# A change to a kernel

A Trainium2 kernel in raw Bass. Each change is traced through the code before it is run; then its result is given, and at the end why.

## The inputs

From the reference program:

~~~python
D_MODEL = 2048
BATCH = 1
SEQ = 256
DEPTH = 1
D_CONV = D_MODEL // 2
CONV_WIDTH = 3
N_HEADS = 16
N_KV_HEADS = 4
HEAD_DIM = 64
D_ATTN = N_HEADS * HEAD_DIM
D_KV = N_KV_HEADS * HEAD_DIM
WINDOW = 128
BLOCK = 128
ROPE_THETA = 10000.0
N_BRANCH = 2
D_FF = 5632
EPS = 1e-6
SPLIT_SIZES = (D_CONV, D_CONV, D_CONV, D_ATTN, D_KV, D_KV, D_MODEL, D_MODEL)
SPLIT_POINTS = tuple(int(p) for p in np.cumsum(SPLIT_SIZES)[:-1])
D_IN_PROJ = int(sum(SPLIT_SIZES))
D_MIX = D_MODEL
CONV_CH = D_MIX // 2
N_Q_HEADS = (D_MIX - CONV_CH) // HEAD_DIM
N_KV_HEADS_2 = 2
GQA_GROUP = N_Q_HEADS // N_KV_HEADS_2
ATTN_CH = N_Q_HEADS * HEAD_DIM
KV_CH = N_KV_HEADS_2 * HEAD_DIM
IN_COLS = 2 * CONV_CH + ATTN_CH + 2 * KV_CH
CONV_K = 31
ROT_DIM = HEAD_DIM // 4
ROPE_THETA_2 = 500000.0
N_KEYS = 128
N_EXPERTS = N_KEYS * N_KEYS
PEER_HEADS = 8
PEER_KEY_DIM = 256
PEER_HALF = PEER_KEY_DIM // 2
PEER_TOPK = 16
PEER_CHUNK = 128
_drawn_inputs = setup_inputs
def setup_inputs(seed=0):
    out = dict(first_inputs(seed))
    for name, value in second_inputs(seed + 1).items():
        if name != "x":
            out[name + "_2"] = value
    return out
def setup_inputs(seed=0):
    import zlib
    import numpy as np
    out = dict(_drawn_inputs(seed))
    spreads = {}
    factors = {'b_gate': 4.656,
     'sink_logits': 8.0,
     'norm1_g_2': 2.89,
     'conv_ln_g_2': 13.504,
     'conv_ln_b_2': 13.058,
     'q_norm_g_2': 7.602,
     'k_norm_g_2': 8.0,
     'attn_sinks_2': 164.902,
     'conv_dw_b_2': 6.001,
     'norm2_g_2': 5.788}
    for name, (base, spread) in spreads.items():
        noise = np.random.default_rng([zlib.crc32(name.encode()), seed]).standard_normal(out[name].shape)
        drawn = base * np.exp(spread * noise) if base else spread * noise
        out[name] = __import__('jax').numpy.asarray(drawn.astype(out[name].dtype))
    for name, factor in factors.items():
        out[name] = (out[name] * factor).astype(out[name].dtype)
    return out
~~~

## The kernel

This version passes the check below. Parts that the changes do not touch are left out, as marked.

~~~python
from contextlib import ExitStack
import numpy as np
import concourse.bass as bass
from concourse import mybir
F32 = mybir.dt.float32
F32R = mybir.dt.float32r
BF16 = mybir.dt.bfloat16
I32 = mybir.dt.int32
U32 = mybir.dt.uint32
ALU = mybir.AluOpType
ACT = mybir.ActivationFunctionType
AX = mybir.AxisListType
D = 2048
S = 256
EPS = 1e-6
NRAW = 5
NHI = 4
LOOK = 3
CONSTS = {}
PARAMS = {}
def _columns(table, sizes):
    at = 0
# ... lines 23 to 30 left out
def constants():
    c = np.zeros((128, N_CONST), np.float32)
    def put(name, a):
        at, n = CONSTS[name]
# ... lines 35 to 49 left out
class Engine:
# ... lines 51 to 63 left out
    def do(self, fn, *marks):
        self.wait(*marks)
        self.n += 1
        self.queue.append(lambda e: fn(e).then_inc(self.sem, 1))
        return (self.sem, self.n)
    def dma(self, fn, landing, *marks):
        self.wait(*marks)
        landing[1] += 16
        self.queue.append(lambda e: fn(e).then_inc(landing[0], 16))
# ... lines 73 to 80 left out
def _program(nc, a, out, ctx):
    def sem(name):
        return ctx.enter_context(nc.semaphore(name))
    PE, DV, AC, PO, SP = [Engine(sem("s_" + n)) for n in ("pe", "dve", "act", "pool", "sp")]
    base = [16640]
    def at(name, shape, dt=F32, offset=None):
# ... lines 87 to 100 left out
    RES = at("RES", [128, 2, D])
    UN = at("UN", [128, 2, D])
    gb_at = base[0]
    GB = at("GB", [128, D])
# ... lines 105 to 107 left out
    XX = at("XX", [128, 16, 2, S], F32R)
    XH, XL = XX[:, :, 0, :], XX[:, :, 1, :]
    STAGE = at("STAGE", [128, 16, S], offset=base[0])
    FH = at("FH", [128, 16, S], F32R)
    UF = at("UF", [128, 16, S], offset=base[0])
# ... lines 113 to 115 left out
        return at(name, shape, dt, offset=arena + where)
    K = 1024
# ... lines 118 to 134 left out
    HP = over("HP", [128, 8, 286], 27 * K)
    SG = over("SG", [128, 4, S], 36 * K)
# ... lines 137 to 152 left out
    BP = at("BP", [128, 2, S], offset=const_at + 4 * CONSTS["mask2"][0])
    TAB = at("TAB", [128, 2, S], BF16, offset=mask1_at)
    KEYS2 = at("KEYS2", [128, 128, 2], BF16, offset=mask1_at + K)
    PS = ctx.enter_context(nc.psum_tensor("PS", [128, 4096], F32))
# ... lines 157 to 161 left out
    def par(name, i, n=1):
        o, _ = PARAMS[name]
        return PAR[:, o + i:o + i + n]
    ident = const("ident")
# ... lines 166 to 169 left out
    l_ident, l_const, l_par, l_small, l_gb, l_gb1, l_bi, l_gb2, l_keys, l_out = [landing("l_" + n) for n in (
        "ident", "const", "par", "small", "gb", "gb1", "bi", "gb2", "keys", "out")]
# ... lines 172 to 185 left out
    def add_units(name, groups, width=512):
        w = a[name]
        for g in groups:
            for u in range(w.shape[1]):
                units.append((w[g, u], w.shape[3]))
    add_units("w_in", [6, 7, 8, 2, 4, 0, 3, 5, 1, 9, 10, 11, 12])
    add_units("w_out_a", range(4))
    for g in range(4):
        add_units("w_in", [13 + g])
        add_units("w_o_attn", [g])
    add_units("w_mix_out", range(4))
    thirds = [range(0, 4), range(4, 8), range(8, 11)]
    for th in thirds:
        for q in th:
            add_units("ffn_w_up", [2 * q, 2 * q + 1, 22 + 2 * q, 23 + 2 * q])
# ... lines 201 to 210 stand in the diff
    add_units("peer_w_q", range(4))
    order = [("up", 0), ("up", 1), ("up", 2), ("down", 1), ("down", 0), ("down", 2)]
    order += [(d, c) for c in range(3, 8) for d in ("up", "down")]
    for way, c in order:
        if way == "up":
            if c < 3:
                add_units("peer_ut", range(4 * c, 4 * c + 4))
            else:
                add_units("peer_ut_rest", range(8 * (c - 3), 8 * (c - 3) + 8))
            continue
        for g in range(4):
            units.extend((a["peer_v"][g, 8 * c + u], 1024) for u in range(8))
    landed, hi_done, lo_done, mm_done = [], [], [], []
    def prepare(n):
        while len(hi_done) <= min(n, len(units) - 1):
            i = len(hi_done)
            while len(landed) <= min(i + NRAW - 1, len(units) - 1):
                j = len(landed)
                free = [hi_done[j - NRAW], lo_done[j - NRAW]] if j >= NRAW else None
                src, w = units[j]
                landed.append(SP.dma(lambda e, j=j, src=src, w=w: e.dma_start(RAW[:, j % NRAW, 0:w], src),
                                     l_raw[j % NRAW], free))
# ... lines 233 to 235 left out
            hi_done.append(AC.do(lambda e, raw=raw, hi=hi: e.activation(hi, raw, ACT.Copy), landed[i], used))
            lo_done.append(DV.do(lambda e, raw=raw, hi=hi, lo=lo: e.tensor_tensor(
                lo, raw, hi.bitcast(F32), ALU.subtract), hi_done[i], landed[i], used))
    background = []
    beside = []
# ... lines 241 to 250 left out
    def step():
        advance(evacuations)
        advance(beside)
        owed[0] += rate[0]
        while owed[0] >= 1:
            owed[0] -= 1
            advance(background)
    def pause(n):
        for _ in range(n):
            yield
# ... lines 261 to 278 left out
    acc_free = [None, None]
    def product(by_token, nk, xh, xl, ready, k0=0, width=512):
        pair = groups[0] % 2
        groups[0] += 1
        banks = [bank(2 * pair), bank(2 * pair + 1)]
        for u in range(nk // 2):
            if u == 3:
                settle()
            i = len(mm_done)
            prepare(i + LOOK)
            hi = HI[:, i % NHI, 0:2 * width].rearrange("p (k n) -> p k n", k=2)
            lo = LO[:, i % NHI, 0:2 * width].rearrange("p (k n) -> p k n", k=2)
            first, last = u == 0, u == nk // 2 - 1
            def fn(e, u=u, hi=hi, lo=lo, first=first, last=last):
                if by_token:
                    for t in range(2):
                        o = banks[t][:, 0:width]
                        for k in range(2):
                            x, y = (z[:, k0 + 2 * u + k, 128 * t:128 * t + 128] for z in (xh, xl))
                            f, l = first and k == 0, last and k == 1
                            e.matmul(o, x, hi[:, k, :], start=f, stop=False, skip_group_check=True)
                            e.matmul(o, x, lo[:, k, :], start=False, stop=False, skip_group_check=True)
                            m = e.matmul(o, y, hi[:, k, :], start=False, stop=l, skip_group_check=True)
                    return m
                for c in range(width // 128):
                    o = banks[c // 2][:, 256 * (c % 2):256 * (c % 2) + 256]
                    for k in range(2):
                        x, y = (z[:, k0 + 2 * u + k, :] for z in (xh, xl))
                        h, w = (z[:, k, 128 * c:128 * c + 128] for z in (hi, lo))
                        f, l = first and k == 0 and c % 2 == 0, last and k == 1 and c % 2 == 1
                        e.matmul(o, h, x, start=f, stop=False, skip_group_check=True)
                        e.matmul(o, h, y, start=False, stop=False, skip_group_check=True)
                        m = e.matmul(o, w, x, start=False, stop=l, skip_group_check=True)
                return m
            mm_done.append(PE.do(fn, hi_done[i], lo_done[i], acc_free[pair] if first else None,
                                 ready(k0 + 2 * u + 1)))
            step()
        return pair, banks, mm_done[-1]
    sum_free = {}
    def product_both(ready, dst, rest, free):
        pair = groups[0] % 2
        groups[0] += 1
        halves = PS[:, 1024 * pair:1024 * pair + 1024].rearrange("p (c h s) -> p c h s", c=2, h=2)
        for u in range(4):
# ... lines 323 to 328 left out
            def fn(e, u=u, hi=hi, lo=lo):
                for c in range(2):
                    o = bank(2 * pair + c)
                    w = slice(128 * c, 128 * c + 128)
                    for k in range(4):
                        e.matmul(o, hi[:, k, w], XX[:, 4 * u + k, :, :].rearrange("p h s -> p (h s)"),
                                 start=u == 0 and k == 0, stop=False, skip_group_check=True)
                    for k in range(4):
                        m = e.matmul(o[:, 0:S], lo[:, k, w], XH[:, 4 * u + k, :], start=False, stop=u == 3 and k == 3,
                                     skip_group_check=True)
                return m
# ... lines 340 to 344 left out
        acc_free[pair] = sum_free[id(rest)] = m_sum = DV.do(lambda e: e.tensor_tensor(
            dst, halves[:, :, 0, :], rest[:], ALU.add), m, m_rest, free())
# ... lines 347 to 349 left out
    t_free = [None] * 4
    held = set()
    def spare():
        while t_next[0] % 4 in held:
            t_next[0] += 1
        i = t_next[0] % 4
        t_next[0] += 1
        return i, bank(4 + i), t_free[i]
    def spare_two():
        t_next[0] += t_next[0] % 2
        (i, _, fr), (i2, _, fr2) = spare(), spare()
# ... lines 361 to 381 left out
    def scale_of_both(m):
        ss, v, y1, y2, y = (SM[:, 232 + at:232 + at + n] for at, n in ((0, 4), (4, 2), (6, 2), (8, 2), (10, 2)))
        parts = SM[:, 0:32].rearrange("p (k x) -> p k x", k=2)[:, :, 0:8].rearrange("p k (t g) -> p k t g", t=2)
        m = DV.do(lambda e: e.tensor_reduce(ss.rearrange("p (k t) -> p k t", k=2), parts, AX.X, ALU.add), m)
        m1 = m = rstd(ss[:, 0:2], 1.0 / D, v, y1, m)
        for _ in range(2):
            m = DV.do(lambda e: e.tensor_tensor(ss[:, 2:4], ss[:, 2:4], y1, ALU.mult), m)
        m = rstd(ss[:, 2:4], 1.0 / D, v, y2, m)
        return y1, m1, (y, DV.do(lambda e: e.tensor_tensor(y, y1, y2, ALU.mult), m))
    def scale_of(parts, m):
        ss, v, y = SM[:, 8:10], SM[:, 10:12], SM[:, 12:14]
        if parts > 1:
            m = DV.do(lambda e: e.tensor_reduce(ss, SSQ[:, :, 0:parts], AX.X, ALU.add), m)
# ... lines 395 to 397 left out
    def scaled(dst, y, gb, q, t, *m):
        c = slice(512 * q, 512 * q + 512)
        return DV.do(lambda e: e.scalar_tensor_tensor(out=dst[:, t, c], in0=RES[:, t, c], scalar=y[:, t:t + 1],
                                                      in1=gb[:, c], op0=ALU.mult, op1=ALU.mult), *m)
    def normed(scale_and_mark, gb, m_g, free, m_id=None):
        y, m_y = scale_and_mark
        m_un, marks, reads = {}, [], []
        def scale(q):
            for t in range(2):
                m_un[q, t] = scaled(UN, y, gb, q, t, m_y, m_g)
        scale(0)
        for q in range(4):
            if q < 3:
                scale(q + 1)
            got = []
            for t in range(2):
                i, b, fr = spare()
                def fn(e, q=q, t=t, b=b):
                    for j in range(4):
                        c = 128 * (4 * q + j)
                        m = e.transpose(b[:, 128 * j:128 * j + 128], UN[:, t, c:c + 128], ident)
                    return m
                m = PE.do(fn, m_un[q, t], fr, m_id or m_const)
                src = b.rearrange("p (k s) -> p k s", k=4)
                h, l = (z[:, 4 * q:4 * q + 4, 128 * t:128 * t + 128] for z in (XH, XL))
                mh = AC.do(lambda e, h=h, src=src: e.activation(h, src, ACT.Copy), m, free)
                ml = DV.do(lambda e, h=h, l=l, src=src: e.tensor_tensor(l, src, h.bitcast(F32), ALU.subtract), mh)
                t_free[i] = [mh, ml]
                got += [mh, ml]
                reads.append(m)
            marks.append(got)
        return (lambda k: marks[k // 4]), m_un[3, 1], reads[-1]
    def split(dh, dl, src, *m):
        mh = AC.do(lambda e: e.activation(dh, src, ACT.Copy), *m)
        ml = DV.do(lambda e: e.tensor_tensor(dl, src, dh.bitcast(F32), ALU.subtract), mh, *m)
# ... lines 433 to 439 stand in the diff
            for g in range(2):
                i, b, fr = spare()
                def fn(e, t=t, g=g, b=b):
                    for j in range(4):
                        c = 128 * (4 * g + j)
                        m = e.transpose(b[:, 128 * j:128 * j + 128], q_tok[:, t, c:c + 128], ident)
                    return m
                m = PE.do(fn, fr, m_in)
                d = qt_[:, 4 * g:4 * g + 4, 128 * t:128 * t + 128]
                t_free[i] = AC.do(lambda e, b=b, d=d: e.activation(
                    d, b.rearrange("p (k s) -> p k s", k=4), ACT.Copy, scale=0.125), m)
                m_q.append(t_free[i])
                yield
            i, b, fr = spare()
            def fn(e, t=t, b=b):
                for j in range(nkv):
                    m = e.transpose(b[:, 128 * j:128 * j + 128], k_tok[:, t, j, :], ident)
                return m
            m_turn = PE.do(fn, fr, m_in)
            d = kt_[:, 0:nkv, 128 * t:128 * t + 128]
            t_free[i] = DV.do(lambda e, b=b, d=d: e.tensor_copy(
                d, b[:, 0:128 * nkv].rearrange("p (k s) -> p k s", k=nkv)), m_turn)
            m_k.append(t_free[i])
            yield
        s4 = sc.rearrange("p (h r) k -> p h r k", r=2)
        stats = [[SM[:, at + 16 * j:at + 16 * j + 16] for j in range(5)] for at in (32, 112)]
        turned = [res_box.get("sc_free")] * 4
        pt_read = [None, None]
        m_mx = [[], []]
        m_ng, m_es, m_sum, m_rd, m_div = [None] * 2, [None] * 2, [None] * 4, [None] * 4, [None] * 4
# ... lines 470 to 492 stand in the diff
            m = DV.do(lambda e: e.tensor_tensor(mx, mx, sink, ALU.max), m_mx[qt], m_small)
            m_ng[qt] = DV.do(lambda e: e.tensor_scalar(ng, mx, -1.0, None, ALU.mult), m)
            m = DV.do(lambda e: e.tensor_tensor(es, sink, mx, ALU.subtract), m)
            m_es[qt] = AC.do(lambda e: e.activation(es, es, ACT.Exp), m)
# ... lines 497 to 515 stand in the diff
                        m = e.transpose(b[:, 128 * j:128 * j + 128], sc[:, 4 * g + j, 128 * kb:128 * kb + 128], ident)
                    return m
                turned[g] = m = PE.do(fn, fr, m_div[g])
                d = pt[:, kb, 4 * g:4 * g + 4, :]
                src = b.rearrange("p (k s) -> p k s", k=4)
                if kb:
                    t_free[i] = AC.do(lambda e, d=d, src=src: e.activation(d, src, ACT.Copy), m, pt_read[g // 2], m_k)
                else:
                    t_free[i] = DV.do(lambda e, d=d, src=src: e.tensor_copy(d, src), m, pt_read[g // 2])
                got.append(t_free[i])
            m_t[g] = got
        def values(qt, half):
            i, b, fr = spare()
            def fn(e):
                for h0 in range(4 * half, 4 * half + 4, per):
# ... lines 531 to 540 stand in the diff
            t_free[i] = sp = split(h, l, b.rearrange("p (k s) -> p k s", k=4), m, res_box.get("dst_free"))
            return sp
        for g in range(4):
            score(0, g)
            yield
        done = [[], []]
        for qt in range(2):
            against_sink(qt)
            yield
            exponent(qt, 0)
            yield
            exponent(qt, 1)
            yield
            divide(qt, 0)
            yield
            for g in range(4):
                if g < 2:
                    exponent(qt, g + 2)
                    yield
                if g < 3:
                    divide(qt, g + 1)
                    yield
                turn_over(qt, g)
                yield
                if qt == 0:
                    score(1, g)
                    yield
                if g % 2:
                    done[qt] += values(qt, g // 2)
                    yield
            res_box[qt] = done[qt]
            res_box["sc_free"] = turned[3]
        res_box["pt_read"] = pt_read[1]
# ... lines 574 to 576 left out
    x_ready, m_un, m_un_read = normed(scale_of(1, m_ssq[0]), GB, m_gb, None, m_ident)
    m_gb_read = m_un
    un = UN[:].rearrange("p t d -> p (t d)")
    q_tok = un[:, 0:2048].rearrange("p (t c) -> p t c", t=2)
    k_tok = un[:, 2048:3072].rearrange("p (t k c) -> p t k c", t=2, k=4)
    turn = un[:, 3072:3584]
    cosv, sinv = (const(n).rearrange("p (t c) -> p t c", t=2) for n in ("cos", "sin"))
    m_rope = []
    def rope(dst, src, t, nh, m):
        c = cosv[:, t, :].unsqueeze(1).to_broadcast([128, nh, 64])
        s = sinv[:, t, :].unsqueeze(1)
        w = turn[:, 0:64 * nh].rearrange("p (h d) -> p h d", d=64)
        before = m_rope[-1] if m_rope else None
        m1 = DV.do(lambda e: e.tensor_tensor(dst, src, c, ALU.mult), m, m_un_read, m_const)
        m2 = DV.do(lambda e: e.tensor_tensor(w[:, :, 0:32], src[:, :, 32:64],
                                             s[:, :, 0:32].to_broadcast([128, nh, 32]), ALU.mult), before)
        m3 = DV.do(lambda e: e.tensor_tensor(w[:, :, 32:64], src[:, :, 0:32],
                                             s[:, :, 32:64].to_broadcast([128, nh, 32]), ALU.mult), before)
        m_rope.append(DV.do(lambda e: e.tensor_tensor(dst, dst, w, ALU.add), m1, m2, m3))
        return m3, m_rope[-1]
    for g in range(2):
        pair, banks, m = product(True, 16, XH, XL, x_ready)
        free = []
        for t in range(2):
            r, _ = rope(q_tok[:, t, 512 * g:512 * g + 512].rearrange("p (h d) -> p h d", d=64),
                        banks[t].rearrange("p (h d) -> p h d", d=64), t, 8, m)
            free.append(r)
        acc_free[pair] = free
    pair, banks, m = product(True, 16, XH, XL, x_ready)
    free = []
    for t in range(2):
        r, w = rope(k_tok[:, t, :, 0:64], banks[t][:, 0:256].rearrange("p (h d) -> p h d", d=64), t, 4, m)
        m_rope.append(DV.do(lambda e, t=t: e.tensor_copy(k_tok[:, t, :, 64:128], k_tok[:, t, :, 0:64]), w))
        free += [r, AC.do(lambda e, t=t, b=banks[t]: e.activation(V1[:, t, :], b[:, 256:512], ACT.Copy), m, r)]
    acc_free[pair] = free
    box1 = {"sc_free": m_un}
# ... lines 613 to 619 stand in the diff
        ma = DV.do(lambda e: e.scalar_tensor_tensor(out=dst[:, 1:S], in0=src[:, 0:S - 1], scalar=par(w, 3 * c),
                                                    in1=dst[:, 1:S], op0=ALU.mult, op1=ALU.add), m)
        return DV.do(lambda e: e.scalar_tensor_tensor(out=dst[:, 0:S - 1], in0=src[:, 1:S], scalar=par(w, 3 * c + 2),
                                                      in1=dst[:, 0:S - 1], op0=ALU.mult, op1=ALU.add), ma)
    y_conv = []
    m_y = m_gb_read
    for half in range(2):
        pair, banks, m = product(False, 16, XH, XL, x_ready)
        acc_free[pair] = m_ct = [AC.do(lambda e, i=i, b=banks[i]: e.activation(CT[:, 2 * i:2 * i + 2, :], two(b),
                                                                              ACT.Copy), m, m_y) for i in range(2)]
        pair, banks, m = product(False, 16, XH, XL, x_ready)
        acc_free[pair] = m_pr = [DV.do(lambda e, i=i, b=banks[i]: e.tensor_tensor(
            PR[:, 2 * i:2 * i + 2, :], two(b), CT[:, 2 * i:2 * i + 2, :], ALU.mult), m, m_ct, m_y) for i in range(2)]
        m_cv = []
        for c in range(4):
            ct = 4 * half + c
            m1 = AC.do(lambda e, c=c, ct=ct: e.activation(CT[:, c, :], PR[:, c, :], ACT.Copy,
                                                          scale=par("cw1", 3 * ct + 1)), m_pr, m_par)
            m_cv.append(taps(CT[:, c, :], PR[:, c, :], "cw1", ct, m1))
        pair, banks, m = product(False, 16, XH, XL, x_ready)
        acc_free[pair] = m_b = [DV.do(lambda e, i=i, b=banks[i]: e.tensor_tensor(
            CT[:, 2 * i:2 * i + 2, :], two(b), CT[:, 2 * i:2 * i + 2, :], ALU.mult), m, m_cv) for i in range(2)]
        h, l = (z[:, 8 + 4 * half:12 + 4 * half, :] for z in (FH, FL))
# ... lines 643 to 645 left out
    def gate(dst, g, banks, m, off, *more):
        return [AC.do(lambda e, c=c: e.activation(dst[:, c, :], two(banks[c // 2])[:, c % 2, :], ACT.Sigmoid,
                                                  bias=par("bg", off + 4 * g + c)), m, m_par, *more)
                for c in range(4)]
    m_ga = []
    for g in range(4):
        pair, banks, m = product(False, 16, XH, XL, x_ready)
        acc_free[pair] = gate(GA[:, 4 * g:4 * g + 4, :], g, banks, m, 0)
        m_ga.append(acc_free[pair])
    m_ya = []
    for g in range(4):
        pair, banks, m = product(False, 8, FH, FL, lambda k: y_conv[(k - 8) // 4], k0=8)
        acc_free[pair] = [DV.do(lambda e, i=i, b=banks[i], d=GA[:, 4 * g + 2 * i:4 * g + 2 * i + 2, :]:
                                e.tensor_tensor(d, two(b), d, ALU.mult), m, m_ga[g]) for i in range(2)]
        m_ya.append(acc_free[pair])
    mix_ready = [None] * 4
    def mixed(js, m_read):
        for j in js:
            mix_ready[j] = split(XH[:, 4 * j:4 * j + 4, :], XL[:, 4 * j:4 * j + 4, :], GA[:, 4 * j:4 * j + 4, :],
# ... lines 665 to 669 left out
        pair, banks, m = product(False, 16, XH, XL, x_ready)
        m_g = gate(GT[:], g, banks, m, 16, m_gt)
        acc_free[pair] = m_g
# ... lines 673 to 678 left out
        pair, banks, m = product(False, 8, FH, FL, lambda k: [box1[0], box1[1]])
# ... lines 680 to 682 left out
        acc_free[pair] = m_1
# ... lines 684 to 714 left out
        pair, banks, m = product(True, 16, XH, XL, lambda k: mix_ready[k // 4])
        acc_free[pair] = residual(banks, m, g, True, m_x)
    m_x_read = mm_done[-1]
    x_ready, m_un, m_un_read = normed(scale_of(4, m_ssq[0]), GB, m_gb, m_x_read)
# ... lines 719 to 721 left out
    def centred(dst, z, c0, ms, free, marks, then):
        for b in range(2):
            srcs = [(c, z[:, c, :]) for c in (2 * b, 2 * b + 1)]
            m = ms[b]
            for c, src in srcs:
                m1 = AC.do(lambda e, c=c, src=src: e.activation(dst[:, c, :], src, ACT.Identity,
                                                                bias=par("fb", c0 + c),
                                                                scale=par("fw", 3 * (c0 + c) + 1)), m, free)
# ... lines 730 to 769 left out
    m_down = m_y_read
    n_ff = 0
    for n, th in enumerate(thirds):
        act_ready = []
        for q in th:
            av, gv = AV[n_ff % 2], GV[n_ff % 2]
            silu = []
            def first(m, av=av, silu=silu):
                silu.append(AC.do(lambda e: e.activation(av[:], av[:], ACT.Silu), m))
            def second(m, av=av, gv=gv, silu=silu, j=4 * (q - th[0]), i=n_ff % 2, act_ready=act_ready, m_down=m_down):
                m = DV.do(lambda e: e.tensor_tensor(gv[:], gv[:], av[:], ALU.mult), m, silu[0])
                ff_free[i] = split(FH[:, j:j + 4, :], FL[:, j:j + 4, :], gv[:], m, m_down)
                act_ready.append(ff_free[i])
            for i, (dst, c0, then) in enumerate(((av, 4 * q, first), (gv, 44 + 4 * q, second))):
                z, marks = ZF[i], []
                ms = [product_both(x_ready, z[:, 2 * b:2 * b + 2, :], BF, lambda i=i: zf_free[i]) for b in range(2)]
# ... lines 786 to 788 left out
        for g in range(4):
            pair, banks, m = product(True, 4 * len(th), FH, FL, lambda k: act_ready[k // 4])
            if n == 2:
                acc_free[pair] = residual_both(banks, m, g, m_un)
            else:
                acc_free[pair] = residual(banks, m, g, False, m_un)
        if n == 0:
            m_gb1 = DV.do(lambda e: e.tensor_tensor(GB1[:], GB1[:], GB[:], ALU.mult), m_gb, m_gb1)
        m_down = mm_done[-1]
    m_x_read = m_down
    y1, m_y1, both = scale_of_both(m_ssq[0])
    x_ready, m_un, m_un_read = normed(both, GB1, m_gb1, m_x_read)
    for q in range(4):
        for t in range(2):
            m_res = scaled(RES, y1, GB, q, t, m_y1, m_gb)
    BI = UF[:].rearrange("p c s -> p (c s)")[:, 0:1280]
    m_bi = PO.dma(lambda e: e.dma_start(BI, rows(a["b_qkv_2"])), l_bi, m_down)
    arena_free = [m_un, ff_free]
    CV = GB[:].rearrange("p (c s) -> p c s", c=8)
    m_pad = DV.do(lambda e: e.memset(HP[:, :, 0:30], 0.0), arena_free)
    m_cv = [None] * 8
    def causal(cs, m_h, taps):
        n = 0
        for c in cs:
            m_cv[c] = DV.do(lambda e, c=c: e.tensor_scalar(CV[:, c, :], HP[:, c, 0:S], par("cw2", 31 * c),
                                                           par("cb2", c), ALU.mult, ALU.add), m_h, m_pad, m_res)
        yield
        for k in range(1, 31):
            for c in cs:
                m_cv[c] = DV.do(lambda e, c=c, k=k: e.scalar_tensor_tensor(
                    out=CV[:, c, :], in0=HP[:, c, k:k + S], scalar=par("cw2", 31 * c + k), in1=CV[:, c, :],
                    op0=ALU.mult, op1=ALU.add), m_cv[c])
# ... lines 821 to 863 stand in the diff
        pair, banks, m = product(True, 16, XH, XL, x_ready, width=w)
        free = []
        for t in range(2):
            d = Z2[:, t, 512 * g:512 * g + w]
            r = DV.do(lambda e, d=d, g=g, w=w, b=banks[t]: e.tensor_tensor(
                d, b[:, 0:w], BI[:, 512 * g:512 * g + w], ALU.add), m, m_bi, arena_free)
            free.append(r)
# ... lines 871 to 876 stand in the diff
        sq = un[:, 2048 * t:2048 * t + 1152]
        ss, v, y = (SM[:, 112 + 20 * (3 * t + i):112 + 20 * (3 * t + i) + 18] for i in range(3))
        m = AC.do(lambda e: e.activation(sq, Z2[:, t, 0:1152], ACT.Square), z_done[t], m_un_read)
        m_qk.append(AC.do(lambda e: e.activation(V2[:, t, :], Z2[:, t, 1152:1280], ACT.Copy), z_done[t]))
        yield
        m = DV.do(lambda e: e.tensor_reduce(ss, sq.rearrange("p (h d) -> p h d", d=64), AX.X, ALU.add), m)
        yield
        m = rstd(ss, 1.0 / 64, v, y, m)
        yield
        m = DV.do(lambda e: e.tensor_tensor(z, z, y.unsqueeze(2).to_broadcast([128, 18, 64]), ALU.mult), m)
        yield
        m = [DV.do(lambda e, i=i, lo=lo, n=n: e.tensor_tensor(
            z[:, lo:lo + n, :], z[:, lo:lo + n, :], QKG[:, i, :].unsqueeze(1).to_broadcast([128, n, 64]), ALU.mult),
# ... lines 890 to 892 left out
        c, s = (w[:, t, :].unsqueeze(1).to_broadcast([128, 18, 8]) for w in (cos2, sin2))
        w4 = [un[:, 2048 * t + 1200 + 144 * i:2048 * t + 1344 + 144 * i].rearrange("p (h d) -> p h d", d=8)
              for i in range(4)]
        ms = [DV.do(lambda e, o=o, r=r, f=f: e.tensor_tensor(o, r, f, ALU.mult), m, m_sin, m_cos)
              for o, r, f in ((w4[0], r1, c), (w4[1], r2, s), (w4[2], r2, c), (w4[3], r1, s))]
        yield
        m1 = DV.do(lambda e: e.tensor_tensor(r1, w4[0], w4[1], ALU.subtract), ms)
        m2 = DV.do(lambda e: e.tensor_tensor(r2, w4[2], w4[3], ALU.add), ms)
        kz = Z2[:, t, 1024:1152].rearrange("p (k d) -> p k d", k=2)
        m3 = [DV.do(lambda e, j=j: e.tensor_copy(KD2[:, t, :, 64 * j:64 * j + 64], kz), m1, m2) for j in range(2)]
        m_qk.extend([m1, m2, m3])
        yield
# ... lines 905 to 917 stand in the diff
        advance(on_pe)
    while beside:
        advance(beside)
    box1["pt_read"] = box2["sc_free"]
    un_free.append(box2["sc_free"])
    rate[0] = 1
    conv_ready = []
    def layer_normed():
        nonlocal m_gb, m_keys
        i, b, fr = spare()
        held.add(i)
        mu = b[:, 0:S]
        HV = HP[:].rearrange("p c s -> p (c s)")[:, 0:2048].rearrange("p (c s) -> p c s", c=8)
        def summed(o, src, c, m):
            return PE.do(lambda e: e.matmul(o, const("mean"), src[:, c, :], start=c == 0, stop=c == 7,
                                            skip_group_check=True), m)
        for c in range(8):
            m = summed(mu, CV, c, [fr, m_cv[c]])
# ... lines 936 to 938 left out
        i2, b, fr = spare()
        held.add(i2)
        var = b[:, 0:S]
        quarters, m_sq = [], []
        for q in range(4):
            c2 = slice(2 * q, 2 * q + 2)
            quarters.append(DV.do(lambda e, c2=c2: e.tensor_tensor(
                CV[:, c2, :], CV[:, c2, :], mu.unsqueeze(1).to_broadcast([128, 2, S]), ALU.subtract), m))
            m_sq.append(AC.do(lambda e, c2=c2: e.activation(HV[:, c2, :], CV[:, c2, :], ACT.Square), quarters[q],
                              m_cv))
            if q % 2:
                yield
        t_free[i] = quarters
        held.discard(i)
        for q in range(4):
            for c in (2 * q, 2 * q + 1):
                m = summed(var, HV, c, [fr, m_sq[q]])
# ... lines 956 to 958 left out
        vv, yy = SG[:, 0, :], SG[:, 1, :]
        t_free[i2] = m = DV.do(lambda e: e.tensor_copy(SG[:, 2, :], var), m)
        held.discard(i2)
        m_yy = rstd(SG[:, 2, :], 1.0, vv, yy, m)
        yield
        for half in range(2):
# ... lines 965 to 967 left out
            ms = [AC.do(lambda e, c=c: e.activation(HV[:, c, :], CV[:, c, :], ACT.Silu, bias=par("lnb", c),
                                                    scale=par("lng", c)), m)
# ... lines 970 to 979 left out
        pair, banks, m = product(True, 8, FH, FL, lambda k: [box2[0], box2[1]], k0=8)
        acc_free[pair] = residual(banks, m, g, False, m_res)
    flush()
    for g in range(4):
        pair, banks, m = product(True, 8, FH, FL, lambda k: conv_ready[k // 4])
        acc_free[pair] = residual(banks, m, g, True, m_res)
    x_ready, m_un, m_un_read = normed(scale_of(4, m_ssq[0]), GB, m_gb, m_x_read)
# ... lines 987 to 1006 left out
        before = last_choice[0]
# ... lines 1008 to 1055 left out
    def against_keys(g, qh, m_qh):
        for t in range(2):
            i, b, fr = spare()
            def fn(e, t=t, b=b):
                for j in range(4):
                    m = e.matmul(b[:, 128 * j:128 * j + 128], qh[:, j, 128 * t:128 * t + 128], KEYT[:, 4 * g + j, :],
                                 start=True, stop=True, skip_group_check=True)
                return m
# ... lines 1064 to 1073 left out
        pair, banks, m = product(False, 16, XH, XL, x_ready)
        qh = QH[g % 2]
        acc_free[pair] = m_qh = [AC.do(lambda e, i=i, qh=qh, b=banks[i]: e.activation(
            qh[:, 2 * i:2 * i + 2, :], two(b), ACT.Copy), m, qh_free[g % 2], box2["pt_read"], conv_ready)
            for i in range(2)]
        evacuations.append(against_keys(g, qh, m_qh))
        background.extend(choose(t, g) for t in range(2))
    m_tab = []
    def tables():
        turned = []
        for t in range(2):
            i, b, fr = spare()
            def fn(e, t=t, b=b):
                for j in range(3):
                    m = e.transpose(b[:, 128 * j:128 * j + 128], TK[:, t, 128 * j:128 * j + 128], ident)
                return m
# ... lines 1090 to 1115 left out
    def gates(r, spread):
        marks = []
        built = [None, None]
        def build(blk):
            k, ts, qs = blk % 2, slice(8 * blk, 8 * blk + 8), slice(4 * blk, 4 * blk + 4)
            def pairs(i, n):
                return TAB[:, i, ts].rearrange("p (q j) -> p q j", j=2).unsqueeze(2).to_broadcast([128, 4, n, 2])
            m_oh = DV.do(lambda e: e.tensor_tensor(
                OH2[:, k], KEYS2[:].unsqueeze(1).to_broadcast([128, 4, 128, 2]), pairs(1, 128), ALU.is_equal),
                m_tab, oh_read[k])
            m = DV.do(lambda e: e.tensor_tensor(
                EQ[:, k], KEYS2[:, 32 * r:32 * r + 32, :].unsqueeze(1).to_broadcast([128, 4, 32, 2]), pairs(0, 32),
                ALU.is_equal), m_tab, oh_read[k])
            built[k] = [m_oh, DV.do(lambda e: e.tensor_tensor(
                GOH[:, k], EQ[:, k].unsqueeze(2).to_broadcast([128, 4, 3, 32, 2]),
                TG[:, qs].unsqueeze(3).to_broadcast([128, 4, 3, 32, 2]), ALU.mult), m)]
        def accumulated(k, b, fr):
            def fn(e):
                for j in range(8):
                    o = b[:, 256 * k + 32 * j:256 * k + 32 * j + 32]
                    for i in range(3):
                        m = e.matmul(o, OH2[:, k, j // 2, :, j % 2], GOH[:, k, j // 2, i, :, j % 2], start=i == 0,
                                     stop=i == 2, skip_group_check=True)
                return m
            return PE.do(fn, built[k], fr)
        def side_by_side(k, b, fr):
            def fn(e):
                for j in range(8):
                    o = b[:, 128 * j:128 * j + 96].rearrange("p (i s) -> p i s", i=3)
                    m = e.matmul(o, OH2[:, k, j // 2, :, j % 2], GOH[:, k, j // 2, :, :, j % 2], start=True,
                                 stop=True, skip_group_check=True)
                return m
# ... lines 1148 to 1151 left out
        for blk in range(32):
# ... lines 1153 to 1157 left out
            if apart:
                i, b, fr = spare_two()
# ... lines 1160 to 1168 left out
            if k == 0:
                i, b, fr = spare()
# ... lines 1171 to 1266 left out
    for c in range(2, 8):
# ... lines 1268 to 1271 left out
        free = down(c, ready[c])
    SP.wait(free)
# ... lines 1274 to 1282 left out
    def _(e):
        AC.run(e)
# ... lines 1285 to 1288 left out
    def _(e):
        PE.run(e)
def _units(w, width=512, tiles=2):
    k, n = w.shape
    u = k // (128 * tiles)
    return np.ascontiguousarray(w.reshape(u, tiles, 128, n // width, width).transpose(3, 0, 2, 1, 4)).reshape(
        n // width, u, 128, tiles * width)
def _columns_of(v):
    v = v.reshape(v.shape[:-1] + (v.shape[-1] // 128, 128))
    return np.moveaxis(np.moveaxis(v, -1, 0), -1, 1).reshape(128, -1)
def kernel(**inputs):
    import concourse.bacc as _bacc
    from concourse.bass_utils import run_bass_kernel_spmd as _run
    g = {k: np.asarray(v) for k, v in inputs.items()}
    w2 = g["w_in_2"]
    d = {
        "x": g["x"].reshape(S, D),
        "consts": constants(),
        "params": np.concatenate([
            _columns_of(g["conv_a_w"][0]), _columns_of(g["ffn_conv_w"][0]), _columns_of(g["ffn_conv_b"][0]),
            _columns_of(g["b_gate"][0]), _columns_of(g["b_in_2"][:2048]), _columns_of(g["conv_dw_w_2"]),
            _columns_of(g["conv_dw_b_2"]), _columns_of(g["conv_ln_g_2"]), _columns_of(g["conv_ln_b_2"])], axis=1),
        "norms": np.stack([g["norm_mix_g"][0], g["norm_ffn_g"][0], g["norm_final_g"], g["norm1_g_2"],
                           g["norm2_g_2"]]),
        "sinks": np.stack([g["sink_logits"][0], g["attn_sinks_2"]]),
        "qkg": np.stack([g["q_norm_g_2"], g["k_norm_g_2"]]),
        "pos": g["positions_2"].reshape(2, 128).T,
        "b_qkv_2": g["b_in_2"][2048:],
        "w_in": _units(g["w_in"][0]),
        "w_out_a": _units(g["w_out_a"][0]),
        "w_o_attn": _units(g["w_o_attn"][0]),
        "w_mix_out": _units(g["w_mix_out"][0]),
        "ffn_w_up": _units(g["ffn_w_up"][0], 256, 4),
# ... lines 1322 to 1328 stand in the diff
        "peer_ut": _units(g["peer_u_2"][:6144].T),
        "peer_ut_rest": _units(g["peer_u_2"][6144:].T, 256, 4),
        "peer_v": _units(g["peer_v_2"]),
    }
    nc = _bacc.Bacc("TRN2", target_bir_lowering=False, num_devices=1)
    arrays, a = {}, {}
    for name, v in d.items():
        v = np.ascontiguousarray(v)
        arrays[f"in_{name}"] = v
        a[name] = nc.dram_tensor(f"in_{name}", v.shape, mybir.dt.from_np(v.dtype), kind="ExternalInput").ap()
    out = nc.dram_tensor("out_0", (S, D), F32, kind="ExternalOutput").ap()
    program(nc, a, out)
    r = _run(nc, [arrays], core_ids=[0])
    return r.results[0]["out_0"].reshape(1, S, D)
~~~

## The check

Each version is built for the chip and then run in the instruction-level simulator with its race detector on. The run must end, and the outputs must be finite and agree with the reference within bounds. A version can fail by a data race, a semaphore race, a deadlock, NaN or inf, wrong values, a read of memory that it has not written, or a refusal by the build. The simulator fills memory that was never written with NaN and refuses most reads of bytes that still belong to an earlier tile.

## Change 1, to the kernel above

~~~diff
--- before.py
+++ after.py
@@ -201,10 +201,10 @@
         for g in range(4):
             for u in range(2 * th[0], 2 * th[-1] + 2):
                 units.append((a["ffn_w_down"][g, u], 1024))
-    add_units("w_in_2c", [2, 0])
+    add_units("w_in_2c", [0, 1])
     add_units("w_in_2q", [0, 1])
     add_units("w_in_2kv", [0], 256)
-    add_units("w_in_2c", [3, 1])
+    add_units("w_in_2c", [2, 3])
     for u0 in (4, 0):
         for g in range(4):
             units.extend((a["w_out_2"][g, u0 + u], 1024) for u in range(4))
@@ -433,7 +433,7 @@
         return [mh, ml]
     def two(b):
         return b.rearrange("p (c s) -> p c s", c=2)
-    def attention(nkv, q_tok, k_tok, v_tok, qt_, kt_, sc, pt, mask, sink, at0, m_in, res_box, on_pool):
+    def attention(nkv, q_tok, k_tok, v_tok, qt_, kt_, sc, pt, mask, sink, at0, m_in, res_box, seen):
         per = 8 // nkv
         m_q, m_k = [], []
         for t in range(2):
@@ -470,23 +470,29 @@
         m_t = [None] * 4
         def score(qt, g):
             mx = stats[qt][0]
+            n = 128 * seen[qt]
+            heads = 512 // n
             m_add = []
-            for r in range(2):
+            for part in range(4 // heads):
                 i, b, fr = spare()
-                def fn(e, r=r, b=b):
-                    for j in range(2):
-                        h = 2 * g + j
-                        m = e.matmul(b[:, 256 * j:256 * j + 256], qt_[64 * r:64 * r + 64, h, 128 * qt:128 * qt + 128],
-                                     kt_[64 * r:64 * r + 64, h // per, :], start=True, stop=True,
-                                     skip_group_check=True)
+                rs = range(2) if heads == 4 else (part,)
+                cols = b.rearrange("p (h k) -> p h k", k=n)
+                def fn(e, rs=rs, cols=cols):
+                    for r in rs:
+                        for j in range(2):
+                            h = 2 * g + j
+                            m = e.matmul(cols[:, j * len(rs) + r - rs[0], :],
+                                         qt_[64 * r:64 * r + 64, h, 128 * qt:128 * qt + 128],
+                                         kt_[64 * r:64 * r + 64, h // per, 0:n], start=True, stop=True,
+                                         skip_group_check=True)
                     return m
                 m = PE.do(fn, fr, m_q, m_k)
-                d = s4[:, 2 * g:2 * g + 2, r, :]
-                mk = mask[:, 256 * qt:256 * qt + 256].unsqueeze(1).to_broadcast([128, 2, 256])
-                t_free[i] = DV.do(lambda e, b=b, d=d, mk=mk: e.tensor_tensor(d, two(b), mk, ALU.add), m, m_turn,
+                d = sc[:, 4 * g:4 * g + 4, 0:n] if heads == 4 else s4[:, 2 * g:2 * g + 2, part, :]
+                mk = mask[:, 256 * qt:256 * qt + n].unsqueeze(1).to_broadcast([128, heads, n])
+                t_free[i] = DV.do(lambda e, cols=cols, d=d, mk=mk: e.tensor_tensor(d, cols, mk, ALU.add), m, m_turn,
                                   turned[g])
                 m_add.append(t_free[i])
-            m_mx[qt].append(DV.do(lambda e: e.tensor_reduce(mx[:, 4 * g:4 * g + 4], sc[:, 4 * g:4 * g + 4, :], AX.X,
+            m_mx[qt].append(DV.do(lambda e: e.tensor_reduce(mx[:, 4 * g:4 * g + 4], sc[:, 4 * g:4 * g + 4, 0:n], AX.X,
                                                             ALU.max), m_add, m_in))
         def against_sink(qt):
             mx, ng, es = stats[qt][0:3]
@@ -497,19 +503,21 @@
         def exponent(qt, g):
             _, ng, es, rsum, rd = stats[qt]
             c = slice(4 * g, 4 * g + 4)
+            n = 128 * seen[qt]
             for h in range(4 * g, 4 * g + 4):
-                m = AC.do(lambda e, h=h: e.activation(sc[:, h, :], sc[:, h, :], ACT.Exp, bias=ng[:, h:h + 1],
+                m = AC.do(lambda e, h=h: e.activation(sc[:, h, 0:n], sc[:, h, 0:n], ACT.Exp, bias=ng[:, h:h + 1],
                                                       accum_out=rsum[:, h:h + 1]), m_ng[qt])
             m = DV.do(lambda e: e.tensor_tensor(rd[:, c], rsum[:, c], es[:, c], ALU.add), m, m_es[qt])
             m_rd[g] = DV.do(lambda e: e.reciprocal(rd[:, c], rd[:, c]), m)
         def divide(qt, g):
             rd = stats[qt][4]
+            n = 128 * seen[qt]
             for h in range(4 * g, 4 * g + 4):
-                m_div[g] = AC.do(lambda e, h=h: e.activation(sc[:, h, :], sc[:, h, :], ACT.Copy,
+                m_div[g] = AC.do(lambda e, h=h: e.activation(sc[:, h, 0:n], sc[:, h, 0:n], ACT.Copy,
                                                              scale=rd[:, h:h + 1]), m_rd[g])
         def turn_over(qt, g):
             got = []
-            for kb in range(2):
+            for kb in range(seen[qt]):
                 i, b, fr = spare()
                 def fn(e, kb=kb, b=b):
                     for j in range(4):
@@ -531,10 +539,10 @@
                     kv = h0 // per
                     c = 128 * (h0 - 4 * half)
                     for r in range(2):
-                        for kb in range(2):
+                        for kb in range(seen[qt]):
                             rhs = pt[:, kb, 2 * h0:2 * h0 + 2 * per, :].rearrange("p (h r) s -> p r h s", r=2)[:, r]
                             m = e.matmul(b[64 * r:64 * r + 64, c:c + 128 * per], v_tok[:, kb, 64 * kv:64 * kv + 64],
-                                         rhs, start=kb == 0, stop=kb == 1, skip_group_check=True)
+                                         rhs, start=kb == 0, stop=kb == seen[qt] - 1, skip_group_check=True)
                 return m
             pt_read[half] = m = PE.do(fn, fr, m_t[2 * half], m_t[2 * half + 1])
             h, l = (z[:, at0 + 4 * half:at0 + 4 * half + 4, 128 * qt:128 * qt + 128] for z in (FH, FL))
@@ -613,7 +621,7 @@
     sc1 = RES[:].rearrange("p t (h k) -> p (t h) k", k=256)
     pt1 = UN[:].rearrange("p t (h k) -> p t h k", k=128)
     background.append(attention(4, q_tok, k_tok, V1, QT, KT, sc1, pt1, const("mask1"), SINK[:, 0, :], 0,
-                                [m_rope[-1], free], box1, False))
+                                [m_rope[-1], free], box1, (2, 2)))
     CT = GB[:, 0:1024].rearrange("p (c s) -> p c s", c=4)
     PR = GB[:, 1024:2048].rearrange("p (c s) -> p c s", c=4)
     def taps(dst, src, w, c, m):
@@ -821,43 +829,51 @@
                 n += 1
                 if n % taps == 0:
                     yield
-    DG = STAGE[:].rearrange("p c s -> p (c s)")[:, 0:2048].rearrange("p (i j) -> p i j", j=128)
-    dg_read = [m_down] * 16
-    diagonals = [0]
-    def causal_pe(c, m_h):
-        i, b, fr = spare()
-        held.add(i)
-        def build(ks):
-            made = []
-            for k in ks:
-                n = diagonals[0] % 16
-                diagonals[0] += 1
-                made.append((k, n, AC.do(lambda e, k=k, n=n: e.activation(
-                    DG[:, n, :], ident, ACT.Copy, scale=par("cw2", 31 * c + k)), dg_read[n])))
-            return made
-        made = build(range(0, 4))
-        for k0 in range(4, 35, 4):
-            yield
-            now, made = made, build(range(k0, min(k0 + 4, 31)))
-            for k, n, m in now:
-                dg_read[n] = m = PE.do(lambda e, k=k, n=n: e.matmul(
-                    b[:, 0:S], DG[:, n, :], HP[:, c, k:k + S], start=k == 0, stop=k == 30, skip_group_check=True),
+    DG = [z[:].rearrange("p c s -> p (c s)")[:, 0:2048].rearrange("p (i j) -> p i j", j=128) for z in (STAGE, UF)]
+    dg_read = [m_down] * 32
+    diagonals = []
+    def diagonal(c, k):
+        n = len(diagonals) % 32
+        d = DG[n // 16][:, n % 16, :]
+        diagonals.append((d, n, AC.do(lambda e: e.activation(d, ident, ACT.Copy, scale=par("cw2", 31 * c + k)),
+                                      dg_read[n])))
+    def build(c, ks):
+        for k in ks:
+            diagonal(c, k)
+            if k % 2:
+                yield
+    def causal_pe(cs, m_h):
+        for c in cs:
+            i, b, fr = spare()
+            held.add(i)
+            for k in range(31):
+                at = 31 * (c - cs[0]) + k
+                if at >= 8 and len(diagonals) < 31 * len(cs):
+                    diagonal(cs[len(diagonals) // 31], len(diagonals) % 31)
+                d, n, m = diagonals[at]
+                dg_read[n] = m = PE.do(lambda e, c=c, k=k, d=d, b=b: e.matmul(
+                    b[:, 0:S], d, HP[:, c, k:k + S], start=k == 0, stop=k == 30, skip_group_check=True),
                     m, m_h, m_pad, fr if k == 0 else None)
-        m_cv[c] = t_free[i] = DV.do(lambda e: e.tensor_scalar(CV[:, c, :], b[:, 0:S], par("cb2", c), None, ALU.add),
-                                    m, m_res)
-        held.discard(i)
-    def conv_input(half, m_h):
+                if k % 4 == 3:
+                    yield
+            m_cv[c] = t_free[i] = DV.do(lambda e, c=c, b=b: e.tensor_scalar(CV[:, c, :], b[:, 0:S], par("cb2", c), None,
+                                                                           ALU.add), m, m_res)
+            held.discard(i)
+            yield
+    def conv_input(p, m_h):
         pair, banks, m = product(False, 16, XH, XL, x_ready)
-        acc_free[pair] = m_sg = [AC.do(lambda e, c=c, banks=banks: e.activation(
-            SG[:, c, :], two(banks[c // 2])[:, c % 2, :], ACT.Sigmoid, bias=par("b2", 8 + 4 * half + c)), m, m_h,
-            arena_free) for c in range(4)]
-        pair, banks, m = product(False, 16, XH, XL, x_ready)
-        acc_free[pair] = m_h = [DV.do(lambda e, c=c, banks=banks: e.scalar_tensor_tensor(
-            out=HP[:, 4 * half + c, 30:286], in0=two(banks[c // 2])[:, c % 2, :], scalar=par("b2", 4 * half + c),
-            in1=SG[:, c, :], op0=ALU.add, op1=ALU.mult), m, m_sg) for c in range(4)]
+        m_sg = [AC.do(lambda e, c=c, b=banks[1]: e.activation(
+            SG[:, (2 * p + c) % 4, :], two(b)[:, c, :], ACT.Sigmoid, bias=par("b2", 8 + 2 * p + c)), m, m_h,
+            arena_free) for c in range(2)]
+        acc_free[pair] = m_h = [DV.do(lambda e, c=c, b=banks[0]: e.scalar_tensor_tensor(
+            out=HP[:, 2 * p + c, 30:286], in0=two(b)[:, c, :], scalar=par("b2", 2 * p + c),
+            in1=SG[:, (2 * p + c) % 4, :], op0=ALU.add, op1=ALU.mult), m, m_sg, arena_free) for c in range(2)]
         return m_h
     m_h = conv_input(0, None)
-    beside.append(causal([0, 1, 2, 3], m_h, 3))
+    beside.append(causal([0, 1], m_h, 3))
+    m_h = conv_input(1, m_h)
+    beside.append(causal([2, 3], m_h, 3))
+    background.append(build(6, range(16)))
     z_done = [[], []]
     for g in range(3):
         w = 512 if g < 2 else 256
@@ -871,6 +887,7 @@
             z_done[t].append(r)
         acc_free[pair] = free
     m_bi_read = free
+    dg_read[16:] = [m_bi_read] * 16
     m_qk = []
     def heads_normed(t):
         z = Z2[:, t, 0:1152].rearrange("p (h d) -> p h d", d=64)
@@ -905,13 +922,14 @@
     box2 = {"sc_free": m_qk, "dst_free": m_down}
     sc2 = UN[:].rearrange("p t (h k) -> p (t h) k", k=256)
     beside.insert(0, together(heads_normed(0), heads_normed(1)))
-    background.append(pause(8))
+    background.append(build(6, range(16, 31)))
     background.append(attention(2, Z2[:, :, 0:1024], KD2, V2, QT2, KT2, sc2, PT2, const("mask2"), SINK[:, 1, :], 8,
-                                m_qk, box2, False))
-    m_h = conv_input(1, m_h)
+                                m_qk, box2, (1, 2)))
+    m_h = conv_input(2, m_h)
+    beside.append(causal([4, 5], m_h, 4))
+    m_h = conv_input(3, m_h)
     m_x_read = mm_done[-1]
-    beside.append(causal([4, 5], m_h, 3))
-    on_pe = [causal_pe(c, m_h) for c in (6, 7)]
+    on_pe = [causal_pe((6, 7), m_h)]
     rate[0] = 2
     while on_pe or 1 not in box2:
         step()
@@ -1322,7 +1340,7 @@
         "ffn_w_down": _units(g["ffn_w_down"][0]),
         "w_in_2q": _units(w2[:, 2048:3072]),
         "w_in_2kv": _units(w2[:, 3072:], 256),
-        "w_in_2c": _units(w2[:, :2048]),
+        "w_in_2c": _units(np.concatenate([w2[:, a:a + 256] for p in range(4) for a in (256 * p, 1024 + 256 * p)], axis=1)),
         "w_out_2": _units(g["w_out_2"]),
         "peer_w_q": _units(g["peer_w_q_2"]),
         "keys": g["peer_sub_keys_2"].transpose(3, 0, 1, 2).reshape(128, 16, 128),
~~~

### Trace

1. Hunks in order.
   - Unit order: `w_in_2c` becomes [0, 1], then [2, 3].
   - `attention` takes `seen`.
   - `score` uses n = 128·seen[qt] keys and packs 512 // n heads into a PSUM bank.
   - `exponent` and `divide` narrow to n columns. `turn_over` and `values` loop over `seen[qt]` key blocks.
   - The first call passes (2, 2).
   - `DG` gains a second half in UF, with 32 slots, `build`, and a `causal_pe` that takes a list of channels. `conv_input` handles a pair p with one product.
   - `dg_read[16:]` is reset after the bias reads.
   - The second call passes (1, 2), with `build` in place of `pause(8)`.
   - Host packing of `w_in_2c` changes.

2. Do weights and units agree? Group p holds columns 256p..256p+255, then 1024+256p onward. In `product(False)`, `banks[c // 2]` puts the value half in banks[0] and the gate half in banks[1]. Biases `2 * p + c` and `8 + 2 * p + c` match. The consumption order is conv 0, 1, then q, q, kv, then conv 2, 3, which equals the unit order. The comprehension's `a` stays local.

3. `SG[:, (2 * p + c) % 4, :]`: p=0 uses 0,1; p=1 uses 2,3; p=2 uses 0,1 again. The sigmoid of p=2 waits on `m_h` of p=1, a later count on the same DV semaphore than p=0's readers. `acc_free[pair] = m_h` names only DV marks, but each of those waits for both `m_sg`, so the ACT reads of banks[1] are covered as well. ACT reads banks[1] and DVE reads banks[0], so the two do not share a bank.

4. Does the second DG half overwrite BI? UF[0:2048] covers BI's 0:1280. The first `build(6, range(16))` makes indices 0..15, all in STAGE. Indices 16..30 come from the generator appended after `dg_read[16:] = [m_bi_read] * 16`, and `dg_read[n]` is looked up when the instruction is made. `m_bi_read` holds the last two DVE adds, which follow the earlier BI reads on that FIFO engine. Closed.

5. Could `build` and `causal_pe` interleave and append diagonals out of order? The first build yields 8 times and has 24 product steps. The second yields 7 times (k=17..29) and ends on its eighth advance, while conv 2 and 3 give 16 steps. The rate's initial value is not printed; the old `pause(8)` fits one advance per step, and then `causal_pe` finds 31 entries. At at=8 it appends index 31 (c=7, k=0, slot 31); at=9 appends index 32 in slot 0, waiting on the matmul of at=0; at=38 appends index 61, the last. Every `diagonals[at]` exists in time.

6. Attention 2 may start one advance earlier than with `pause(8)`. `heads_normed` shows its last `m_qk.extend` on about the seventh advance (lines 890-892 are left out), and `advance(beside)` comes before the background in a step. The marks are there by the eighth.

7. `causal` pairs: `HP[:, 2 * p + c, 30:286]` gives 0,1 / 2,3 / 4,5 / 6,7, each passed with its own `m_h`. `m_pad` writes columns 0:30 only. `m_cv[6]` and `m_cv[7]` come from DVE after the k=30 matmul, and the mean matmuls wait on `m_cv[c]`. By then all diagonals have been read. `held` has one slot at a time, and every wait names an instruction already queued, so no cycle appears.

8. `score` with qt=1 of either call: n=256, heads=2, two parts. `cols[:, j, :]` goes to `s4[:, 2g:2g+2, part, :]`, as in the old code. Each part has its own `spare()` bank, so r=0 and r=1 write different banks.

9. `score` with qt=0 of the second call: n=128, heads=4, one part. The index `j * len(rs) + r - rs[0]` is 2j+r, and the head row 4g+2j+r is right. The columns fill 4·128 = 512 words, one bank. Each region is one matmul with start and stop, so the cleared bits harm no sum.

10. Are those four matmuls safe in one bank? Operands are `qt_[64 * r:64 * r + 64, ...]` and `kt_[64 * r:64 * r + 64, ...]`. With r=0 the contraction rows are partitions 0-63, with r=1 partitions 64-127: two row tiles of the array. All four outputs span 128 partitions of the same `b`, hence the same bank and all four quadrants. The Trainium skill's PSUM page says that different row tiles may not access one bank at the same time and that software must synchronise them; such writes raise the collision error at four or more columns. Here each writes 128.

11. Does issue order close that? The TensorE page says matmuls start and complete in program order, yet those on distinct row groups run concurrently, about 4 ns apart. The second r=0 matmul (j=1) is followed directly by r=1, j=0. The four are in one `fn`, and `PE.do` attaches the increment only to the last, `return m`; no wait stands between them. The old code kept them apart: `for r in range(2)` took a fresh `spare()` per r. The removed separation is not replaced, and g=0..3 repeats it four times.

12. Narrowed softmax: the row max, exponent, sum and divide all use 0:n, so columns 128:256 of `sc2` are not read for qt=0. `score(1, g)` writes them after `turned[g]`. If the mask is causal, the dropped block contributed zero; the mask's construction is left out.

13. `turn_over` with one block takes the DVE branch. `values` has start and stop both at kb=0, and `pt[:, 1]` is first read at qt=1 after its ACT copy, which still waits `m_k`. The r halves there write partitions 64r..64r+63 with full contraction: column tiles on different quadrants, which are allowed.

14. Weighing: buffers, unit order, diagonal slots and marks hold. The one rule broken is on a fixed path: qt=0 of the second attention puts two row tiles into one bank with nothing between them. If the check treats same-engine matmuls as ordered, the numbers are right and the version passes. By the chip's rule it is an unordered PSUM bank conflict, so B is the forecast, with real doubt about whether the simulator models it.

Verdict before the run: it fails with a data race (chance of passing: 46 in 100).

### Result

The version failed with a data race.

~~~text
PsumBankConflict: PSUM bank conflict (core 0): PE WRITE(PS) and the earlier PE WRITE(PS) both use PSUM bank 4, partitions 0-31, and nothing orders them: the earlier instruction is PE instruction #9278 and engine PE is only synchronized with PE instructions through #9252. PSUM collision: two Tensor Engine matmuls from different row tiles (stationary operands at SBUF partitions 0 and 64, tiling mode 64x128) write the same PSUM bank quadrant (partitions 0-127 and 0-127) without ordering. The PE array runs different row tiles of one tiling mode concurrently; on trn2 this is NRT error 1004 (PSUM_COLLISION) at 4 or more fp32 columns per matmul and silently wrong sums at 1-2 columns.
Prior Instruction I-25837 :  PE Matmult out=[dt.float32@PS_set+2304:[[4096, 128], [1, 128]]] in=[dt.float32@KT2_81_set:[[512, 64], [1, 128]], dt.float32@QT_67_set+256:[[2048, 64], [1, 128]]] start_tensor_calc=True stop_tensor_calc=True tile_size=(64, 128) tile_position=(0, 0) 
Current Instruction I-25838 :  PE Matmult out=[dt.float32@PS_set+2176:[[4096, 128], [1, 128]]] in=[dt.float32@KT2_81_set+32768:[[512, 64], [1, 128]], dt.float32@QT_67_set+131072:[[2048, 64], [1, 128]]] start_tensor_calc=True stop_tensor_calc=True tile_size=(64, 128) tile_position=(64, 0) 
~~~

## Trying a fix

Steps 10 and 11 found it: I-25837 is r=0, j=1 and I-25838 r=1, j=0, row tiles 0 and 64, both in bank 4. The packing in `score` set it off. A bank per `part` separates the row tiles; `values` needs no mending.

~~~diff
--- before.py
+++ after.py
@@ -472,10 +472,10 @@
             mx = stats[qt][0]
             n = 128 * seen[qt]
-            heads = 512 // n
+            heads = 2
             m_add = []
             for part in range(4 // heads):
                 i, b, fr = spare()
-                rs = range(2) if heads == 4 else (part,)
-                cols = b.rearrange("p (h k) -> p h k", k=n)
+                rs = (part,)
+                cols = b[:, 0:heads * n].rearrange("p (h k) -> p h k", k=n)
                 def fn(e, rs=rs, cols=cols):
                     for r in rs:
@@ -488,5 +488,5 @@
                     return m
                 m = PE.do(fn, fr, m_q, m_k)
-                d = sc[:, 4 * g:4 * g + 4, 0:n] if heads == 4 else s4[:, 2 * g:2 * g + 2, part, :]
+                d = s4[:, 2 * g:2 * g + 2, part, 0:n]
                 mk = mask[:, 256 * qt:256 * qt + n].unsqueeze(1).to_broadcast([128, heads, n])
                 t_free[i] = DV.do(lambda e, cols=cols, d=d, mk=mk: e.tensor_tensor(d, cols, mk, ALU.add), m, m_turn,
~~~

Each part now takes its own `spare()` slot, and a reused slot waits for the DVE add that read it, so the row tiles never meet in one bank. With n=128 a part fills 256 words, and `d` matches its two heads of n columns. The slot count per group is the old one. The remaining risk is a later fault that the early stop hid, in the diagonals or in left-out mask and scheduling lines. Chance of passing: 83 in 100.

The patched version passed the check.

The pass confirms that one `spare()` bank per `part` removes the reported conflict; the patched version was not run on a chip. It cures the fault by separate banks, adding no wait between the matmuls. It gives up the four-head packing at qt=0, so each group again makes two DVE adds; the narrowing stays. The forecast's "waits for the DVE add that read it" is too narrow: `t_free[i]` may hold an ACT copy's mark.

## Why change 1 failed

The deciding rule stands on the Trainium skill's PSUM page: different row tiles of one tiling mode may not write one bank × quadrant at once, and software must order them; disjoint columns do not help. Before the change, `for r in range(2)` drew a `spare()` bank for each r. A chip would be harmed: the page gives error 1004 at four or more fp32 columns, and each matmul here writes 128.

The trace in hindsight. The forecast of a failure was right, by the real cause. Steps 10 and 11 decided it; step 11 even names the reported pair.

Step 7 has a false phrase: "`held` has one slot at a time" holds inside `causal_pe`, but `layer_normed` adds `i2` before it discards `i`, so two are held there.

Step 5 leans on the unprinted initial rate, and step 6's "about the seventh advance" rests on left-out lines; step 12 leaves the mask open.

The result settles step 14's doubt: the check does model row tiles and does not take TensorE queue order as enough. The patched version keeps the one-block path of steps 12 and 13, so that narrowing passes the check.

To carry over. When a change packs several matmuls into one PSUM bank, compare the start partitions of their operands: matmuls of one tiling mode on different row tiles that write the same quadrant of that bank need a wait or an explicit drain between them, or separate banks, even with disjoint columns.
